# A change to a kernel

A Trainium2 kernel in raw Bass. Each change is traced through the code before it is run; then its result is given, and at the end why.

## The inputs

From the reference program:

~~~python
D_MODEL = 1024
BATCH = 1
SEQ = 256
DEPTH = 2
HEAD_DIM = 64
EPS = 1e-6
DA_HEADS = 4
DA_QK = HEAD_DIM
DA_V = 2 * HEAD_DIM
DA_WIDTH = DA_HEADS * DA_V
Q_BLOCK = 128
ROPE_THETA = 500000.0
ROT_DIM = HEAD_DIM // 4
SC_WIDTH = 256
SC_GROUPS = 4
CONV_W = 3
GLA_HEADS = 4
GLA_DK = 32
GLA_DV = 64
GLA_KW = GLA_HEADS * GLA_DK
GLA_VW = GLA_HEADS * GLA_DV
GLA_GATE_RANK = 16
GLA_GATE_TEMP = 16.0
GLA_CHUNK = 64
MIX_WIDTH = DA_WIDTH + SC_WIDTH + GLA_VW
IN_SIZES = (DA_HEADS * 2 * DA_QK, DA_HEADS * 2 * DA_QK, DA_WIDTH,
            SC_WIDTH, SC_WIDTH, SC_WIDTH,
            GLA_KW, GLA_KW, GLA_VW, GLA_VW, GLA_GATE_RANK)
IN_WIDTH = 3088
PEER_HEADS = 8
PEER_NKEYS = 128
PEER_EXPERTS = PEER_NKEYS * PEER_NKEYS
PEER_HALF = 128
PEER_QDIM = 2 * PEER_HALF
PEER_TOPK = 16
PEER_TOKEN_BLOCK = 128
GRID_W = 64
CTX_LEN = 256
N_MOD = 6
NORM_EPS = 1e-6
LN_EPS = 1e-5
A_WIDTH = 3 * D_MODEL // 4
A_HEAD_DIM = 64
A_HEADS = A_WIDTH // A_HEAD_DIM
A_RANK_W = 64
A_RANK_A = 64
def setup_inputs(seed=0):
    out = dict(first_inputs(seed))
    for name, value in second_inputs(seed + 1).items():
        if name != "x":
            out[name + "_2"] = value
    return out
def setup_inputs(seed=0):
    import zlib
    import numpy as np
    out = dict(_drawn_inputs(seed))
    spreads = {}
    factors = {'diff_norm': 2.687,
     'gla_norm': 3.771,
     'norm_ffn': 3.918,
     'l0_norm1_2': 4.778,
     'l0_w2_2': 7.631,
     'l0_a0_2': 4.387,
     'l0_lnx_g_2': 29.627,
     'l0_lnx_b_2': 29.146,
     'l0_norm2_2': 12.306,
     'l1_mod_b_2': 3.251,
     'l1_norm1_2': 8.0,
     'l1_q_norm_2': 8.0,
     'l1_k_norm_2': 8.0,
     'l1_dw_b_2': 64.0,
     'l1_cn_g_2': 64.0,
     'l1_cn_b_2': 64.0,
     'l1_norm2_2': 35.703,
     'norm_f_2': 7.949}
    for name, (base, spread) in spreads.items():
        noise = np.random.default_rng([zlib.crc32(name.encode()), seed]).standard_normal(out[name].shape)
        drawn = base * np.exp(spread * noise) if base else spread * noise
        out[name] = jnp.asarray(drawn.astype(out[name].dtype))
    for name, factor in factors.items():
        out[name] = (out[name] * factor).astype(out[name].dtype)
    return out
~~~

## The kernel

This version passes the check below. Parts that the changes do not touch are left out, as marked.

~~~python
from contextlib import ExitStack, contextmanager
from itertools import accumulate, chain
import numpy as np
import concourse.bass as bass
from concourse import mybir
F32 = mybir.dt.float32
U32 = mybir.dt.uint32
I32 = mybir.dt.int32
ALU = mybir.AluOpType
ACT = mybir.ActivationFunctionType
AX_X = mybir.AxisListType.X
P = 128
D = 1024
# ... lines 14 to 21 left out
PK_H, PK_KEYS, PK_TOP = 8, 128, 16
SLOTS = PK_H * PK_TOP
# ... lines 24 to 45 left out
    row, col = p[:, None] % CH, np.arange(CH)[None, :]
    upper, upper_eq = row < col, row <= col
    out["chunk_masks"] = np.concatenate([upper, upper_eq] * 2, axis=1)
    out["chunk_half"] = row // 16 == col // 16
    out["chunk_lower"] = (row > col) & (row // 16 == col // 16)
    out["chunk_eye"] = row == col
    out["chunk_of"] = p[:, None] // CH == np.arange(P // CH)[None, :]
    out["eye64"] = (p[:, None] % 64 == np.arange(64)[None, :])
    out["mean256"] = np.full((P, P), 1.0 / 256)
    pos = np.arange(SEQ)
    inv2 = f(10000.0) ** (-np.arange(0, 32, 2, dtype=f) / f(32))
    ang2 = np.stack([(pos // 64).astype(f)[:, None] * inv2, (pos % 64).astype(f)[:, None] * inv2], axis=1)
    for name, fn in (("axial_cos", np.cos), ("axial_sin", np.sin)):
        out[name] = fn(ang2.astype(np.float64)).reshape(2, P, 32).transpose(1, 0, 2).reshape(P, 64)
    out["reset"] = np.broadcast_to(np.arange(512) % CH != 0, (P, 512))
    n = np.arange(SEQ, dtype=np.float64)
    ang = 2 * np.pi * ((n[:, None] * n[None, :]) % SEQ) / SEQ
    out["dft_t_cos"] = (np.cos(ang) / 16).reshape(2, P, SEQ).transpose(1, 0, 2).reshape(P, -1)
    out["dft_t_sin"] = (np.sin(ang) / 16).reshape(2, P, SEQ).transpose(1, 0, 2).reshape(P, -1)
    c = p % 64
    angc = 2 * np.pi * ((c[:, None] * c[None, :]) % 64) / 64
    same = p[:, None] // 64 == p[None, :] // 64
    out["dft_c_cos"] = np.where(same, np.cos(angc) / 8, 0)
    out["dft_c_nsin"] = np.where(same, -np.sin(angc) / 8, 0)
    return {k: np.ascontiguousarray(v, dtype=f) for k, v in out.items()}
def layer_constants():
    rows = []
    for i in range(2):
        lam = 0.8 - 0.6 * np.exp(-0.3 * i)
        rows.append([lam, 1.0 - lam, i * EXPERTS])
    return np.ascontiguousarray(np.broadcast_to(np.array(rows, np.float32)[:, None, :], (2, P, 3)))
_n = [0]
@contextmanager
def stage(nc, *signals):
    _n[0] += 1
    with ExitStack() as s:
        sems = [s.enter_context(nc.semaphore(f"s{_n[0]}_{name}")) for name in signals]
        with nc.Block(f"stage{_n[0]}_{signals[0]}", no_gpsimd_drain=True) as block:
            yield (block, *sems)
        nums = sorted(x.num for x in sems)
        starts = [n for n in nums if n - 1 not in nums]
        for a in starts:
            nc.sync.sem_clear(range(a, min(n + 1 for n in nums if n >= a and n + 1 not in nums)))
        nc.all_engine_barrier(sem_only=True)
def linker(engine, sem):
    count = [0]
    def link(ins):
        count[0] += 1
        ins.then_inc(sem, 1)
        engine.wait_ge(sem, count[0])
    return link
def view(ap, *dims, off=0):
    return bass.AP(ap.tensor, ap.offset + off, [list(ap.ap[0])] + [list(d) for d in dims])
def bcast_row(row, n):
    return row.partition_broadcast(n)
class Core:
    def __init__(self, ps, tiles):
        self.ps = ps
        self.ident = tiles["ident"]
        self.ones64 = tiles["ones64"]
        self.headsel = tiles["headsel"]
        self.iota16 = tiles["iota16"]
        self.iota128 = tiles["iota128"]
        self.inv_freq = tiles["inv_freq"]
        self.chunk_masks = tiles["chunk_masks"]
        self.chunk_lower = tiles["chunk_lower"]
        self.chunk_half = tiles["chunk_half"]
        self.chunk_eye = tiles["chunk_eye"]
        self.chunk_of = tiles["chunk_of"]
        self.eye64 = tiles["eye64"]
        self.mean256 = tiles["mean256"]
        self.axial_cos = tiles["axial_cos"]
        self.axial_sin = tiles["axial_sin"]
        self.causal = self.reset = self.dft_t_cos = self.dft_t_sin = self.dft_c_cos = self.dft_c_nsin = None
MIXER_CONSTS = ("causal", "reset", "dft_t_cos", "dft_t_sin", "dft_c_cos", "dft_c_nsin")
def load_consts(nc, ctx, consts, names):
    tiles = {name: ctx.enter_context(nc.sbuf_tensor(f"c_{name}{_n[0]}", [P, consts[name].shape[1]], F32)) for name in names}
    with stage(nc, "consts_in") as (block, consts_in):
        @block.sync
        def _(sp):
            for name in names:
                sp.dma_start(tiles[name][:], consts[name]).then_inc(consts_in, 16)
            sp.wait_ge(consts_in, 16 * len(names))
# ... lines 129 to 136 stand in the diff
        G = s.enter_context(nc.sbuf_tensor(f"G{_n[0]}", [P, D], F32))
        MR = [[s.enter_context(nc.sbuf_tensor(f"MR{_n[0]}_{n}{m}", [P, D], F32)) for m in range(2)] for n in range(len(mods))]
        junk = s.enter_context(nc.sbuf_tensor(f"nj{_n[0]}", [P, D], F32))
        st = s.enter_context(nc.sbuf_tensor(f"st{_n[0]}", [P, 4, T], F32))
        with stage(nc, "gain_in", "early_in", "squares", "mean_sq", "root", "act_step", "dve_step", "normed", "turned", "turned_out") as (
                block, gain_in, early_in, squares, mean_sq, root, act_step, dve_step, normed, turned, turned_out):
            @block.sync
            def _(sp):
                sp.dma_start(G[:], bcast_row(gain, P)).then_inc(gain_in, 16)
                for n, rows in enumerate(mods):
                    for m in range(2):
                        sp.dma_start(MR[n][m][:], bcast_row(rows[m], P)).then_inc(gain_in, 16)
                for to, src in early:
                    sp.dma_start(to, src).then_inc(early_in, 16)
                if early:
                    sp.wait_ge(early_in, 16 * len(early))
            @block.scalar
            def _(act):
                link = linker(act, act_step)
                for t in range(T):
                    link(act.activation(junk[:], X[:, t, :], ACT.Square, accum_out=st[:, 0, t:t + 1]))
                act.sem_inc(squares, 1)
                act.wait_ge(mean_sq, 1)
                act.activation(st[:, 2, :], st[:, 1, :], ACT.Sqrt).then_inc(root, 1)
                if HT is not None:
                    for t in range(T):
                        for half in range(2):
                            act.wait_ge(turned, 2 * t + half + 1)
                            act.copy(HT[:, 4 * half:4 * half + 4, t * P:(t + 1) * P],
                                     c.ps[2 * t + half][:].rearrange("p (a b) -> p a b", a=4)).then_inc(turned_out, 1)
            @block.vector
            def _(dve):
                link = linker(dve, dve_step)
                dve.wait_ge(gain_in, 16 + 32 * len(mods))
                for n in range(len(mods)):
                    link(dve.scalar_tensor_tensor(MR[n][0][:], MR[n][0][:], 1.0, G[:], ALU.add, ALU.mult))
                dve.wait_ge(squares, 1)
                dve.tensor_scalar(st[:, 1, :], st[:, 0, :], 1.0 / D, EPS, ALU.mult, ALU.add).then_inc(mean_sq, 1)
                dve.wait_ge(root, 1)
                link(dve.reciprocal(st[:, 3, :], st[:, 2, :]))
                for t in range(T):
                    if mods:
                        link(dve.scalar_tensor_tensor(H[:, t, :], X[:, t, :], st[:, 3, t:t + 1],
                                                      MR[t // per][0][:], ALU.mult, ALU.mult))
                        dve.tensor_tensor(H[:, t, :], H[:, t, :], MR[t // per][1][:], ALU.add).then_inc(normed, 1)
                    else:
                        dve.scalar_tensor_tensor(H[:, t, :], X[:, t, :], st[:, 3, t:t + 1], G[:],
                                                 ALU.mult, ALU.mult).then_inc(normed, 1)
            @block.tensor
            def _(pe):
                if HT is None:
                    return
                for t in range(T):
                    pe.wait_ge(normed, t + 1)
                    for k in range(KT):
                        ins = pe.transpose(c.ps[2 * t + k // 4][:, (k % 4) * P:(k % 4 + 1) * P],
                                           H[:, t, k * P:(k + 1) * P], c.ident[:])
                        if k % 4 == 3:
                            ins.then_inc(turned, 1)
def load_all(sp, load, w_in, pairs, n_chunks, first):
    if first is not None:
        sp.sem_inc(w_in[0], 16)
    else:
        load(sp, 0, 0)
    if pairs:
        load(sp, 0, 1)
    if pairs > 1:
        with sp.Fori(1, pairs) as i:
            load(sp, i, 0)
            load(sp, i, 1)
    if pairs and n_chunks % 2:
        load(sp, pairs, 0)
def linear_stage(nc, c, W, n_chunks, width, lhs, T, put, rows=P, gate=None, first=None):
    kt = W.shape[1]
    pairs = n_chunks // 2
    nb = 2 if pairs else 1
    with ExitStack() as s:
        wb = [first if b == 0 and first is not None else s.enter_context(nc.sbuf_tensor(f"wb{_n[0]}_{b}", [P, kt, width], F32))
              for b in range(nb)]
        tmp = s.enter_context(nc.sbuf_tensor(f"gated{_n[0]}", [P, width], F32)) if gate else None
# ... lines 217 to 270 left out
def linear_t_stage(nc, c, W, n_chunks, blocks, HT, tokens, put, first=None):
# ... lines 272 to 274 left out
    with ExitStack() as s:
        wb = [first if b == 0 and first is not None else s.enter_context(nc.sbuf_tensor(f"wt{_n[0]}_{b}", [P, kt, width], F32))
# ... lines 277 to 352 left out
def in_order(*programs):
    heads = [[next(program, None), program] for program in programs]
    while any(tick is not None for tick, _ in heads):
        head = min((h for h in heads if h[0] is not None), key=lambda h: h[0])
# ... lines 357 to 359 left out
class Shares:
    def __init__(self, every):
# ... lines 362 to 365 left out
        self.vector_upto = [m + 1 - n for m, n in enumerate(self.tensor_upto)]
# ... lines 367 to 369 left out
class PeerRoom:
    def __init__(self, nc, scope, per_head, beside=None):
        def sb(name, n, dt=F32):
            return scope.enter_context(nc.sbuf_tensor(f"{name}{_n[0]}", [P, n], dt))
        self.nk = PK_H if per_head else 1
        self.slots = RING if beside is None else beside.ring
        ring = sb("ring", self.slots * D)
        self.ring = ring[:].rearrange("p (n d) -> p n d", d=D)
        self.operands = sb("operands", OPERANDS)[:] if beside is None else beside.region[:, 0:OPERANDS]
        self.lists = sb("lists", LISTS)[:]
        self.search_i = sb("search_i", 3 * PK_H * PK_TOP + 2 * SLOTS, U32)
        n = KT * PK_CHUNK * P
        if beside is None:
            self.pieces = [((2 * i, 2 * i + 2), ring[:, i * n:(i + 1) * n]) for i in range(4)]
            self.heads_before = {i: i // 2 + 2 for i in range(0, 16, 4)}
        else:
            self.pieces = [((0, 2), ring[:, 0:n]), ((2, 4), ring[:, n:2 * n]), ((4, 6), beside.region[:, OPERANDS:OPERANDS + n]),
                           ((6, 7), ring[:, 2 * n:2 * n + n // 2]), ((7, 8), beside.inputs[:, 0:n // 2])]
# ... lines 388 to 402 left out
def peer_early(nc, scope, w_q, keys, per_head, beside=None):
    room = PeerRoom(nc, scope, per_head, beside)
# ... lines 405 to 411 left out
def peer(nc, c, X, H, w_q, room, per_head, u, v, base, gate_row=None, beside=None):
    T = 2
    nk, ring, raw, HT, slots_n = room.nk, room.ring, room.raw, room.HT, room.slots
    shares = Shares(2 if beside is None else 3)
    with ExitStack() as s:
        def sb(name, shape, dt=F32):
            return s.enter_context(nc.sbuf_tensor(f"{name}{_n[0]}", shape, dt))
        QT = room.operand(2 * PK_H * T * P).rearrange("p (n t) -> p n t", n=2 * PK_H)
        KY = room.operand(2 * nk * P)
        sc = room.list_of(2 * PK_H * P)
        sc2 = room.list_of(2 * PK_H * P)
        top = room.list_of(2 * PK_H * PK_TOP).rearrange("p (n k) -> p n k", k=PK_TOP)
        top_f = room.list_of(2 * PK_H * PK_TOP).rearrange("p (n k) -> p n k", k=PK_TOP)
        best = room.list_of(PK_H * PK_TOP).rearrange("p (n k) -> p n k", k=PK_TOP)
        part_f = room.list_of(2 * SLOTS).rearrange("p (m n) -> p m n", m=2)
        row = room.list_of(SLOTS)
        top_i = room.search_i[:, 0:2 * PK_H * PK_TOP].rearrange("p (n k) -> p n k", k=PK_TOP)
        best_i = room.search_i[:, 2 * PK_H * PK_TOP:3 * PK_H * PK_TOP]
        part_i = room.search_i[:, 3 * PK_H * PK_TOP:].rearrange("p (m n) -> p m n", m=2)
        shift = sb("shift", [P, T, PK_H, PK_TOP])
        esum = sb("esum", [P, 2, PK_H])
# ... lines 433 to 442 left out
        names = [f"w_in{n}" for n in range(1, PIECES)] + [f"landed{k}" for k in range(slots_n)]
        others = () if beside is None else beside.SIGNALS
        with stage(nc, "keys_turned", "keys_out", "projected", "queries_out", "scored", "scores_out", "step", "shifted",
                   "exped", "decoded", "used", "tensor_used", "diag_ready", "gelu_done", "weighed", "sums_out",
                   *names, *others) as (
                block, keys_turned, keys_out, projected, queries_out, scored, scores_out, step, shifted,
                exped, decoded, used, tensor_used, diag_ready, gelu_done, weighed, sums_out, *sems):
            w_in, landed = (None, *sems[0:PIECES - 1]), sems[PIECES - 1:PIECES - 1 + slots_n]
            if beside is not None:
                beside.begin(sems[PIECES - 1 + slots_n:], projected, queries_out, scored, scores_out)
            ROWS = 2 * T * SLOTS
            LAST = shares.tensor_rows[-1] % SLOTS
            def tensor(pe):
# ... lines 456 to 460 left out
                def project(h):
# ... lines 462 to 465 left out
                    if h >= 4:
                        pe.wait_ge(queries_out, h - 3)
# ... lines 468 to 474 left out
                def score(p):
                    t, first, last = PARTS[p]
                    pe.wait_ge(queries_out, last)
# ... lines 478 to 495 left out
                for k, m in enumerate(shares.tensor_rows):
# ... lines 497 to 501 left out
                    pe.wait_ge(landed[m % slots_n], 16 * (m // slots_n + 1))
                    for half in range(2):
                        ins = pe.matmul(c.ps[SUM_BANKS[half]][:], diag[:, k % DIAGS, :],
                                        ring[:, m % slots_n, half * HALF_D:(half + 1) * HALF_D], start=(n == 1), stop=(n == LAST))
                    ins.then_inc(tensor_used, 1)
            def scalar(act):
                def queries(*heads):
                    for h in heads:
                        act.wait_ge(projected, h + 1)
                        act.copy(QT[:, 2 * h:2 * h + 2, :].rearrange("p a b -> p (a b)"), c.ps[h % 4][:]).then_inc(queries_out, 1)
                def scores(p):
# ... lines 513 to 516 left out
                    for i, bank in enumerate(PART_BANKS[p]):
                        ins = act.copy(sc[:, (2 * first + 4 * i) * P:(2 * first + 4 * i + 4) * P], c.ps[bank][:])
# ... lines 519 to 537 left out
                for t in range(T):
# ... lines 539 to 543 left out
                    act.wait_ge(used, shares.vector_upto[2 * t * SLOTS + SLOTS - 1])
                    act.activation(weight[:, t, :], dots[:, t, :], ACT.Gelu).then_inc(gelu_done, 1)
                    act.wait_ge(weighed, t + 1)
                    for k, m in enumerate(shares.tensor_rows):
# ... lines 548 to 550 left out
                        if n // shares.every >= DIAGS:
                            yield m - shares.every * DIAGS + 1
                        if k >= DIAGS:
                            act.wait_ge(tensor_used, k - DIAGS + 1)
                        act.activation(diag[:, k % DIAGS, :], c.ident[:], ACT.Copy, scale=weight[:, t, n:n + 1]).then_inc(diag_ready, 1)
            def vector(dve):
                steps = [0]
                def mark(ins):
                    ins.then_inc(step, 1)
                    steps[0] += 1
                    return steps[0]
                def top16(rows, width, out_v, out_i):
                    def at(buf, i):
                        return buf[:, i * width:(i + 1) * width]
                    for i in rows:
                        n = mark(dve.max(out_v[:, i, 0:8], at(sc, i)))
                        yield
                    dve.wait_ge(step, n)
                    for i in rows:
                        dve.max_index(out_i[:, i, 0:8], out_v[:, i, 0:8], at(sc, i))
                        yield
                    for i in rows:
                        n = mark(dve.match_replace(at(sc2, i), out_v[:, i, 0:8], at(sc, i), -3.0e38))
                        yield
                    dve.wait_ge(step, n)
                    for i in rows:
                        n = mark(dve.max(out_v[:, i, 8:16], at(sc2, i)))
                        yield
                    dve.wait_ge(step, n)
                    for i in rows:
                        n = mark(dve.max_index(out_i[:, i, 8:16], out_v[:, i, 8:16], at(sc2, i)))
                        yield
                    dve.wait_ge(step, n)
                def search(p):
                    t, first, last = PARTS[p]
                    nh = last - first
                    hs, rows = slice(first, last), slice(2 * first, 2 * last)
                    slots, off = slice(first * PK_TOP, last * PK_TOP), first * 2 * PK_TOP
                    cells = slice(first * 256, last * 256)
                    ns = nh * PK_TOP
                    dve.wait_ge(scores_out, p + 1)
                    yield from top16(range(2 * first, 2 * last), PK_KEYS, top, top_i)
                    dve.tensor_copy(top_f[:, rows], top_i[:, rows])
                    n = mark(dve.tensor_tensor(sc[:, cells].rearrange("p (h i j) -> p h i j", h=nh, i=PK_TOP),
                                               view(top, [32, nh], [1, PK_TOP], [0, PK_TOP], off=off),
                                               view(top, [32, nh], [0, PK_TOP], [1, PK_TOP], off=off + 16), ALU.add))
                    yield
                    dve.wait_ge(step, n)
                    yield from top16(range(first, last), PK_TOP * PK_TOP, best, best_i.rearrange("p (n k) -> p n k", k=PK_TOP))
                    dve.tensor_tensor(shift[:, t, hs], best[:, hs], view(best[:, hs], [PK_TOP, nh], [0, PK_TOP]),
                                      ALU.subtract).then_inc(shifted, 1)
                    yield
                    dve.tensor_scalar(part_i[:, 0, slots], best_i[:, slots], 4, None, ALU.logical_shift_right)
                    n = mark(dve.tensor_scalar(part_i[:, 1, slots], best_i[:, slots], 15, None, ALU.bitwise_and))
                    yield
                    dve.wait_ge(step, n)
                    n = mark(dve.tensor_copy(part_f[:, :, slots], part_i[:, :, slots]))
                    yield
                    for m in range(2):
                        dve.wait_ge(step, n)
                        n = mark(dve.tensor_tensor(sc[:, cells].rearrange("p (a b) -> p a b", b=16),
                                                   view(part_f[:, m, slots], [1, ns], [0, 16]),
                                                   view(c.iota16[:], [0, ns], [1, 16]), ALU.is_equal))
                        yield
                        dve.wait_ge(step, n)
                        n = mark(dve.tensor_tensor(sc2[:, cells].rearrange("p (h k a) -> p h k a", h=nh, a=16),
                                                   sc[:, cells].rearrange("p (h k a) -> p h k a", h=nh, a=16),
                                                   view(top_f, [32, nh], [0, PK_TOP], [1, 16], off=off + 16 * m), ALU.mult))
                        yield
                        dve.wait_ge(step, n)
                        n = mark(dve.tensor_reduce(e12[:, m, slots], sc2[:, cells].rearrange("p (a b) -> p a b", b=16),
                                                   AX_X, ALU.add))
                        yield
                    dve.wait_ge(step, n)
                    n = mark(dve.scalar_tensor_tensor(row[:, slots], e12[:, 0, slots], float(PK_KEYS), e12[:, 1, slots],
                                                      ALU.mult, ALU.add))
                    yield
                    dve.wait_ge(step, n)
                    if base is not None:
                        n = mark(dve.tensor_scalar(row[:, slots], row[:, slots], base, None, ALU.add))
                        yield
                        dve.wait_ge(step, n)
# ... lines 633 to 642 stand in the diff
                    sh = shift[:, t].rearrange("p a b -> p (a b)")
                    dve.wait_ge(exped, (3, 5)[t])
                    n = mark(dve.tensor_reduce(esum[:, 0, :], shift[:, t], AX_X, ALU.add))
                    yield
                    dve.wait_ge(step, n)
                    n = mark(dve.reciprocal(esum[:, 1, :], esum[:, 0, :]))
                    yield
                    dve.wait_ge(step, n)
                    n = mark(dve.tensor_tensor(gate[:].rearrange("p (a b) -> p a b", b=PK_TOP), shift[:, t],
                                               view(esum[:, 1, :], [1, PK_H], [0, PK_TOP]), ALU.mult))
                    yield
                    dve.wait_ge(step, n)
                    dve.wait_ge(gelu_done, t + 1)
                    dve.tensor_tensor(weight[:, t, :], weight[:, t, :], gate[:], ALU.mult).then_inc(weighed, 1)
                    yield
                def weighted(m):
                    t, _, n = row_of(m)
                    i = shares.vector_upto[m] - shares.vector_upto[(2 * t + 1) * SLOTS] + 1 - int(shares.on_tensor((2 * t + 1) * SLOTS))
                    to = acc[:, i % 2, :]
                    dve.wait_ge(landed[m % slots_n], 16 * (m // slots_n + 1))
                    if i <= 2:
                        dve.tensor_scalar(to, ring[:, m % slots_n, :], weight[:, t, n:n + 1], None,
                                          ALU.mult).then_inc(used, 1)
                    else:
                        dve.wait_ge(used, shares.vector_upto[m] - 2)
                        dve.scalar_tensor_tensor(to, ring[:, m % slots_n, :], weight[:, t, n:n + 1], to,
                                                 ALU.mult, ALU.add).then_inc(used, 1)
                def finish(t):
                    dve.wait_ge(used, shares.vector_upto[(2 * t + 2) * SLOTS - 1])
                    n = mark(dve.tensor_tensor(acc[:, 0, :], acc[:, 0, :], acc[:, 1, :], ALU.add))
                    yield
                    dve.wait_ge(step, n)
                    dve.wait_ge(tensor_used, shares.tensor_upto[(2 * t + 2) * SLOTS - 1])
                    for half in range(2):
                        cols = slice(half * HALF_D, (half + 1) * HALF_D)
                        ins = dve.tensor_tensor(acc[:, 0, cols], acc[:, 0, cols], c.ps[SUM_BANKS[half]][:], ALU.add)
                        if half == 0:
                            yield
                    ins.then_inc(sums_out, 1)
                    yield
                    dve.wait_ge(sums_out, t + 1)
                    if gate_row is not None:
                        n = mark(dve.tensor_tensor(acc[:, 0, :], acc[:, 0, :], gate_row, ALU.mult))
                        yield
                        dve.wait_ge(step, n)
                    n = mark(dve.tensor_tensor(X[:, t, :], X[:, t, :], acc[:, 0, :], ALU.add))
                    yield
                    dve.wait_ge(step, n)
                yield -1
                for b in range(KEY_BANKS):
                    dve.wait_ge(keys_turned, b + 1)
                    width = min(512, 2 * nk * P)
                    dve.tensor_copy(KY[:, b * 512:b * 512 + width], c.ps[4 + b][:, 0:width]).then_inc(keys_out, 1)
                for _ in search(0):
                    pass
                later = (chain(search(1), search(2)), iter(()))
                next_tile = (chain(search(3), search(4)), iter(()))
                finishing = iter(())
                for t in range(T):
                    weights = weigh(t)
                    for n in range(SLOTS):
                        yield 2 * t * SLOTS + n
                        dot(t, n)
                        take(later[t], 3)
                        if n >= 8:
                            take(finishing, 1)
                        if 100 <= n < 103:
                            take(weights, 1)
                    yield (2 * t + 1) * SLOTS
                    take(next_tile[t], 6)
                    for _ in weights:
                        pass
                    dve.wait_ge(weighed, t + 1)
                    for n in range(SLOTS):
                        m = (2 * t + 1) * SLOTS + n
                        if not shares.on_tensor(m):
                            if n:
                                yield m
                            weighted(m)
                            take(next_tile[t], 3)
# ... lines 723 to 729 left out
            def _(sp):
# ... lines 731 to 733 left out
                if beside is not None:
                    beside.sync(sp)
            @block.gpsimd
            def _(pool):
                for m in range(ROWS):
# ... lines 739 to 742 left out
                    if m < slots_n:
                        if m in room.heads_before:
                            pool.wait_ge(projected, room.heads_before[m])
                    elif shares.on_tensor(m - slots_n):
                        pool.wait_ge(tensor_used, shares.tensor_upto[m - slots_n])
                    else:
                        pool.wait_ge(used, shares.vector_upto[m - slots_n])
                    place = t * SLOTS + n
                    pool.indirect_dma_start(
                        out=ring[:, m % slots_n, :], out_offset=None, in_=(u, v)[table],
                        in_offset=bass.IndirectOffsetOnAxis(ap=idx_u[:, place:place + 1], axis=0),
                    ).then_inc(landed[m % slots_n], 16)
                pool.wait_ge(used, shares.vector_upto[ROWS - 1])
                pool.wait_ge(tensor_used, shares.tensor_upto[ROWS - 1])
                pool.dma_reset()
            @block.tensor
            def _(pe):
                in_order(tensor(pe), *(() if beside is None else (beside.tensor(pe), beside.tensor_chain(pe))))
            @block.scalar
            def _(act):
                in_order(scalar(act), *(() if beside is None else (beside.scalar(act),)))
            @block.vector
            def _(dve):
                in_order(vector(dve), *(() if beside is None else (beside.vector(dve), beside.vector_chain(dve))))
# ... lines 767 to 801 left out
def head_norm_stage(nc, buf, sq, st, n, width, gain, eps=EPS, out_scale=None):
    b3 = buf.rearrange("p (n w) -> p n w", n=n)
    s3 = sq.rearrange("p (n w) -> p n w", n=n)
    with stage(nc, "dve_step", "mean_sq", "root") as (block, dve_step, mean_sq, root):
        @block.vector
        def _(dve):
# ... lines 808 to 813 left out
            if out_scale is not None:
# ... lines 815 to 821 left out
def first_mixer(nc, c, I, L, X, scratch, consts, ROPE):
    T = 2
    def row(name):
        return I[name][L]
    with ExitStack() as mx:
        def sm(name, shape, dt=F32):
            return mx.enter_context(nc.sbuf_tensor(f"{name}_{L}", shape, dt))
        H = sm("fb_H", [P, T, D])
        LC = sm("LC", [P, 3])
        c.causal = load_consts(nc, mx, consts, ["causal"])["causal"]
        HT = sm("fb_HT", [P, KT, T * P])
# ... lines 833 to 836 left out
        with ExitStack() as s:
# ... lines 838 to 841 left out
            norm_stage(nc, c, X, T, row("norm_mix"), H, HT, early=early)
            linear_stage(nc, c, W, 8, IN1 // 8, lambda k, t: HT[:, k, t * P:(t + 1) * P], T,
                         lambda dve, col, t, psum: dve.tensor_copy(PR[:, t, bass.ds(col, IN1 // 8)], psum), first=first)
        differential_attention(nc, c, I, L, LC, ROPE, PR, H, MT)
# ... lines 846 to 848 left out
        gla(nc, c, I, L, PR, H, MT, scratch, (Wo_first[:], Wo[:, :, 0:512]))
# ... lines 850 to 852 left out
def first_peer(nc, c, I, L, X, beside=None):
    with ExitStack() as s:
        H = s.enter_context(nc.sbuf_tensor(f"Hp{_n[0]}", [P, 2, D], F32))
# ... lines 856 to 858 left out
        room, early = peer_early(nc, s, w_q, keys, False, beside)
        early.append((LC[:], I["layer_consts"][L]))
        norm_stage(nc, c, X, 2, I["norm_ffn"][L], H, room.HT, early=early)
        peer(nc, c, X, H, w_q, room, False, I["peer_u"].rearrange("l e d -> (l e) d"),
             I["peer_v"].rearrange("l e d -> (l e) d"), LC[:, 2:3], None, beside)
def differential_attention(nc, c, I, L, LC, ROPE, PR, O, MT):
    with ExitStack() as s:
        def sb(name, shape, dt=F32):
# ... lines 867 to 994 left out
        def sb(name, shape, dt=F32):
# ... lines 996 to 1133 left out
def product_keys(nc, c, I, w, X, seq, mod_row, layer, beside=None):
    Xq = X[:, 2 * seq:2 * seq + 2, :]
    with ExitStack() as s:
        H = s.enter_context(nc.sbuf_tensor(f"Hf{_n[0]}", [P, 2, D], F32))
        G2 = s.enter_context(nc.sbuf_tensor(f"G2{_n[0]}", [P, D], F32))
        room, early = peer_early(nc, s, w("pq"), [w("sk1"), w("sk2")], True, beside)
        early.append((G2[:], bcast_row(mod_row(seq, 5), P)))
        norm_stage(nc, c, Xq, 2, w("norm2"), H, room.HT, [(mod_row(seq, 4), mod_row(seq, 3))], early=early)
        peer(nc, c, Xq, H, w("pq"), room, True, w("pu"), w("pv"), None, G2[:], beside)
def last_mixer(nc, c, w, X, mod_row):
    with ExitStack() as mx:
        HT = mx.enter_context(nc.sbuf_tensor("last_HT", [P, KT, 4 * P], F32))
# ... lines 1146 to 1151 left out
        with ExitStack() as hs:
            H = hs.enter_context(nc.sbuf_tensor("last_H", [P, 4, D], F32))
            norm_stage(nc, c, X, 4, w("norm1"), H, HT, [(mod_row(q, 1), mod_row(q, 0)) for q in range(2)],
# ... lines 1155 to 1228 left out
def rwkv_prelude(nc, c, w, consts, X, seq, kept, mod_row):
    S_ = SEQ
    NB = A_BLK
    with ExitStack() as s:
        def sb(name, shape, dt=F32):
# ... lines 1234 to 1238 left out
        HT = sb("HT", [P, KT, S_])
        Z = sb("Z", [P, 21, S_])
        with ExitStack() as s2:
            first = s2.enter_context(nc.sbuf_tensor(f"pre{seq}_first", [P, KT, 3 * P], F32))
            with ExitStack() as s3:
                H = s3.enter_context(nc.sbuf_tensor(f"pre{seq}_H", [P, 2, D], F32))
                norm_stage(nc, c, X[:, 2 * seq:2 * seq + 2, :], 2, w("norm1"), H, HT, [(mod_row(seq, 1), mod_row(seq, 0))],
# ... lines 1246 to 1319 left out
class Recurrence:
# ... lines 1321 to 1324 left out
    Q_BANKS = (3, 0, 1, 2)
    def __init__(self, nc, scope, c, w, kept, seq, ring, units=range(len(UNITS))):
        self.c, self.w, self.kept, self.seq, self.ring = c, w, kept, seq, ring
# ... lines 1328 to 1337 left out
        before = self.at
# ... lines 1339 to 1358 left out
    def begin(self, sems, projected, queries_out, scored, scores_out):
# ... lines 1360 to 1364 left out
        self.peer_projected, self.peer_queries_out, self.peer_scored, self.peer_scores_out = projected, queries_out, scored, scores_out
# ... lines 1366 to 1375 left out
    def sync(self, sp):
        sp.wait_ge(self.peer_projected, PK_H)
# ... lines 1378 to 1386 left out
    def tensor(self, pe):
# ... lines 1388 to 1392 left out
        for u, (_, d, pair) in enumerate(self.units):
# ... lines 1394 to 1396 left out
            if u == 0:
                pe.wait_ge(self.peer_queries_out, PK_H)
# ... lines 1399 to 1438 left out
            def level(n, g):
# ... lines 1440 to 1445 left out
                for j, t, qp, q in self.chunks(g):
                    def times(bank, to, left, right):
                        return pe.matmul(c.ps[bank][qp, to:to + CH], CM[qp, j, left, :], CM[qp, j, right, :],
# ... lines 1449 to 1465 left out
            def times_all(bank, g, left, right, signal):
                for j, t, qp, q in self.chunks(g):
                    ins = pe.matmul(c.ps[bank][qp, t * P:(t + 1) * P], left(qp, j), right[qp, j, :], start=True, stop=True,
# ... lines 1469 to 1491 left out
            for q in range(4):
                qp = slice(CH * q, CH * (q + 1))
                bank = c.ps[self.Q_BANKS[q]]
                for t in range(4):
# ... lines 1496 to 1502 left out
                    for g in range(2):
                        pe.matmul(bank[side(g), m_to], UA[qp, 4 * g + t, side(1 - g)], tok[qp, t, 1, side(g)],
                                  start=True, stop=True, tile_position=(CH * q, 64 * g))
                    for g in range(2):
                        pe.matmul(bank[side(g), g_to], tok[qp, t, 1, side(g)], UA[qp, 4 * g + t, side(g)],
                                  start=True, stop=False, tile_position=(CH * q, 64 * g))
                    for g in range(2):
                        ins = pe.matmul(bank[side(g), g_to], tok[qp, t, 2, side(g)], tok[qp, t, 3, side(g)],
# ... lines 1511 to 1614 left out
    def vector(self, dve):
# ... lines 1616 to 1629 left out
        for u, (_, d, pair) in enumerate(self.units):
# ... lines 1631 to 1724 left out
            for q in range(4):
                yield at(72 + 2 * q)
                dve.wait_ge(self.q_done, 4 * u + q + 1)
                bank = c.ps[self.Q_BANKS[q]]
                dve.tensor_tensor(self.MTs[:, q:NC:4, :], self.MTs[:, q:NC:4, :], four(bank[:, 0:256]), ALU.add)
                dve.tensor_copy(self.Gs[:, q:NC:4, :], four(bank[:, 256:512])).then_inc(self.q_out, 1)
# ... lines 1731 to 1861 left out
        def sb(name, shape, dt=F32):
# ... lines 1863 to 2055 left out
def program(nc, I, consts, out, v_scratch, mod_dram):
# ... lines 2057 to 2062 left out
    with ExitStack() as ctx:
        ctx.enter_context(nc.allow_non_contiguous_dma(reason="columns of small vectors"))
        c = setup(nc, ctx, consts)
        X = ctx.enter_context(nc.sbuf_tensor("X", [P, 4, D], F32))
        with stage(nc, "x_in") as (block, x_in):
            @block.sync
            def _(sp):
                sp.dma_start(X[:, 2:4, :], I["x"].rearrange("b (t p) d -> p (b t) d", p=P)).then_inc(x_in, 16)
                sp.dma_start(X[:, 0:2, :], I["ctx"].rearrange("b (t p) d -> p (b t) d", p=P)).then_inc(x_in, 16)
# ... lines 2072 to 2106 left out
    arrays, I, consts = {}, {}, {}
# ... lines 2108 to 2110 left out
        return nc.dram_tensor(name, a.shape, mybir.dt.from_np(a.dtype), kind="ExternalInput").ap()
# ... lines 2112 to 2122 left out
~~~

## The check

Each version is built for the chip and then run in the instruction-level simulator with its race detector on. The run must end, and the outputs must be finite and agree with the reference within bounds. A version can fail by a data race, a semaphore race, a deadlock, NaN or inf, wrong values, a read of memory that it has not written, or a refusal by the build. The simulator fills memory that was never written with NaN and refuses most reads of bytes that still belong to an earlier tile. The race detector takes semaphore waits and drains, with what follows from them, as order. Queue order serves between TensorE's matmuls and transposes, except in the row-tile case below; on another engine it does not order a compute instruction's write after an earlier compute instruction's read, whatever the distance. It also counts as data races, when nothing orders them, two engines on one PSUM bank and 32-partition quadrant, reads included; two matmuls from different row tiles of one tiling mode into one bank and quadrant; and two Pool instructions in which different Q7 cores both read or both write the same 16 partitions, the cores being counted from each operand's start partition. A wait on an engine's compute instruction covers its earlier compute instructions. Most reads of SBUF or PSUM bytes last written under another tensor's name are refused, padding included.

## Change 1, to the kernel above

~~~diff
--- before.py
+++ after.py
@@ -129,8 +129,10 @@
     return tiles
 def setup(nc, ctx, consts):
     tiles = load_consts(nc, ctx, consts, [name for name in consts if name not in MIXER_CONSTS])
-    banks = [ctx.enter_context(nc.psum_tensor(f"bank{i}", [P, 512], F32)) for i in range(8)]
-    return Core(banks, tiles)
+    banks = ctx.enter_context(nc.psum_tensor("banks", [P, 8, 512], F32))
+    core = Core([banks[:, i, :] for i in range(8)], tiles)
+    core.two = [banks[:, 2 * i:2 * i + 2, :].rearrange("p a b -> p (a b)") for i in range(4)]
+    return core
 def norm_stage(nc, c, X, T, gain, H, HT, mods=(), early=()):
     per = T // max(len(mods), 1)
     with ExitStack() as s:
@@ -633,10 +635,15 @@
                     places = slice(t * SLOTS + first * PK_TOP, t * SLOTS + last * PK_TOP)
                     dve.tensor_copy(idx_u[:, places], row[:, slots]).then_inc(decoded, 1)
                     yield
+                spare = c.two[0:2] if beside is None else None
                 def dot(t, n):
                     m = 2 * t * SLOTS + n
+                    if m == slots_n:
+                        dve.wait_ge(queries_out, PK_H)
+                    if spare is not None and m >= slots_n:
+                        dve.wait_ge(used, shares.vector_upto[m] - 2)
                     dve.wait_ge(landed[m % slots_n], 16 * (m // slots_n + 1))
-                    dve.tensor_tensor_reduce(out=ring[:, m % slots_n, :], in0=ring[:, m % slots_n, :], in1=H[:, t, :],
+                    dve.tensor_tensor_reduce(out=ring[:, m % slots_n, :] if spare is None or m < slots_n else spare[m % 2], in0=ring[:, m % slots_n, :], in1=H[:, t, :],
                                              scale=1.0, scalar=0.0, op0=ALU.mult, op1=ALU.add,
                                              accum_out=dots[:, t, n:n + 1]).then_inc(used, 1)
                 def weigh(t):
~~~

### Trace

1. The hunks, in order.
- `setup`: eight `bank{i}` tensors of [128, 512] become one PSUM tensor `banks` [128, 8, 512]. `Core.ps` becomes a list of access patterns, and `core.two[i]` joins banks 2i and 2i+1 into 1024 columns.
- `peer`, `spare`: `c.two[0:2]` (banks 0-1 and 2-3) if `beside is None`, else None.
- `dot`: a wait on `queries_out` for 8 at `m == slots_n`, and a wait on `used` for `vector_upto[m] - 2` where `spare` is used.
- `dot`, output: for `m >= slots_n` the elementwise product goes to `spare[m % 2]` instead of its ring slot.

2. Space and shape. Before: 8 × 2048 B = 16384 B per partition. After: 8 × 512 × 4 = 16384 B, exactly the PSUM of a partition. Bank i starts at 2048·i, so every matmul output still stays in one bank.

3. Do the old uses accept an access pattern in place of a tensor? `c.ps[4 + b][:, 0:width]`, `c.ps[h % 4][:]`, `c.ps[2 * t + half][:].rearrange("p (a b) -> p a b", a=4)` and `bank[side(g), m_to]` slice two dimensions. `banks[:, i, :]` has two dimensions: partitions, and 512 columns at step 1. The partition step is now 4096 elements, one full row of the new tensor. `view` copies `ap.ap[0]` and `ap.offset`, so it would keep both. Merging `"p a b -> p (a b)"` over two adjacent banks is legal, since the outer step is 512 and the inner count is 512. No printed use needs a tensor handle.

4. Is the new output legal? The instruction is on VectorE, with both tensor inputs (`ring`, `H`) in SBUF and a PSUM output in fp32. The Trainium skill's PSUM page lets VectorE write 4-byte dtypes there. The one-bank limit it states is for a matmul output. For a VectorE write over two banks it gives no limit; the advanced page states that one instruction may read several banks. The shape is [128, 1024] on both sides, and `accum_out` stays in `dots`. Nothing printed refuses it.

5. Is the product ever read? The result used later is `dots[:, t, n:n + 1]`, read by the Gelu activation. `weighted` and the diagonal matmuls read ring slots after a fresh gather of a `v` row and a `landed` wait. The product is scratch in both versions.

6. Ring lifetime. For `m < slots_n` the product is still in place; afterwards the slot is only read. The gather for row m waits `pool.wait_ge(used, shares.vector_upto[m - slots_n])`, and the dot's `.then_inc(used, 1)` remains. The read is therefore complete before the slot is refilled. That closes the slot reuse.

7. Two writes into one spare pair. The plain ring likely has at least 16 slots, since `heads_before` has keys 0, 4, 8 and 12. Taking 16: m=16 writes pair 0, m=17 pair 1, m=18 pair 0 again. All first dots are vector rows, so `vector_upto[18] = 19` and the wait is for 17. Rows 0 to 16 are then done, row 16 included. At m=127 the wait is 126, which covers row 125. At m=256 (t=1, n=0) `vector_upto[256] - 2` leaves only the immediately preceding vector row open, a `weighted` row, so the last dots 126 and 127 are complete. At m=383 row 381 is covered. The write-after-write is ordered each time.

8. Can that `used` wait block? Before row m, VectorE has issued `vector_upto[m] - 1` increments of `used`, one more than needed. All come from the same in-order queue, so it cannot.

9. Banks 0-3 against projection. PE writes head h there and ScalarE evacuates it with `act.copy(QT..., c.ps[h % 4][:]).then_inc(queries_out, 1)`. Could a dot overtake head 7? `if m == slots_n: dve.wait_ge(queries_out, PK_H)` stops the first spare write until all eight copies are done. Each copy waited on its `projected`, so the matmuls are covered too. Later dots stand behind this wait in the VectorE queue.

10. Can the `queries_out` wait deadlock? Projection needs weights, PE, and ScalarE copies. With 16 slots, slot 12's gather already needs `projected` ≥ 8, and dot 12 precedes dot 16. The remaining ScalarE copies could be held only if ScalarE stood behind a later VectorE step. Search part 2 needs scores of heads up to the last, and `score` waits `queries_out, last`. The order of ScalarE's program is in left-out lines, so this is not fully provable. The wait also applies with `beside`, where it is only an extra delay unless that program feeds back. No printed line shows such a cycle.

11. Banks 0-3 against scores. `PART_BANKS` is left out. If tile 1's scores sat in banks 0-3 while tile 0's dots ran, the products would destroy them. Evidence from `Recurrence`: its first unit waits `pe.wait_ge(self.peer_queries_out, PK_H)`, and its `Q_BANKS = (3, 0, 1, 2)` covers those four banks. A wait on the queries alone is useful for banks that become free once the queries are out. Score signals are passed to it separately. The printed part points to scores in banks 4-7, without proving it.

12. Banks 0-3 against sums. `finish(0)` is taken from n=8 of tile 1's dots, and reads `c.ps[SUM_BANKS[half]]`. Dots 256 to 263 have by then written banks 0-3, so sums there would be lost. `SUM_BANKS` is left out as well. With `beside`, the recurrence cycles through all of 0-3 beside the same peer code, whose accumulation stays open across many rows. Sum banks shared with it would already clash in the passing kernel, so they lie in 4-7. The keys are in `4 + b`, copied before `search(0)`.

13. Bank conflicts with other engines. With projection finished, PE and ScalarE have no printed access to banks 0-3 in a plain peer stage. Search steps on VectorE work on SBUF. With `beside`, `spare` is None, so the recurrence's banks are untouched.

14. Stage end. Pool waits `used` for `vector_upto[ROWS - 1]` before it reaches the barrier. That count covers every spare write, so the next stage's writes to banks 0-3 are ordered. `queries_out` has only its eight ScalarE increments, and is cleared after the block. No new semaphore race appears.

15. Weighing. The riskiest access is the product written to `spare[m % 2]` in banks 0-3. Against projection it is closed by the `queries_out` wait at `m == slots_n`, and against itself by `used` ≥ `vector_upto[m] - 2`. What remains open is the unseen assignment of score and sum banks, and the printed recurrence argues for 4-7. The forecast is that this version passes; a clash in an unseen bank assignment would be the most likely way to fail.

Verdict before the run: it passes the check (chance of passing: 79 in 100).

### Result

The version passed the check.

## Why change 1 passed

A near version failed with a data race:

~~~text
RaceCondition: Single-core race (core 0)
WRITE(banks) without proper synchronization with prior op WRITE(banks) which is DVE instruction #389, but this WRITE is only synchronized with DVE instructions through #378.
Prior Instruction I-5035 : DVE TENSOR_TENSOR_REDUCE wait:S[s21_landed0]>=32 out=[dt.float32@banks_set:[[4096, 128], [1, 1024]], dt.float32@dots20_set+16:[[256, 128], [1, 1]]] in=[dt.float32@ring19_set:[[16384, 128], [1, 1024]], dt.float32@Hp19_set:[[2048, 128], [1, 1024]], 0, 1] isa_opcode=174 verify=True op_name=TENSOR_TENSOR_REDUCE rd1_en=True subdim=0 shape=CustomDveShape.TTSS imm2=0.0 row=1 perf_max=0 stateful=False 
[cut]
~~~

From that version to this one:

~~~diff
--- before.py
+++ after.py
@@ -636,11 +636,13 @@
                     dve.tensor_copy(idx_u[:, places], row[:, slots]).then_inc(decoded, 1)
                     yield
-                spare = c.two[0] if beside is None else None
+                spare = c.two[0:2] if beside is None else None
                 def dot(t, n):
                     m = 2 * t * SLOTS + n
                     if m == slots_n:
                         dve.wait_ge(queries_out, PK_H)
+                    if spare is not None and m >= slots_n:
+                        dve.wait_ge(used, shares.vector_upto[m] - 2)
                     dve.wait_ge(landed[m % slots_n], 16 * (m // slots_n + 1))
-                    dve.tensor_tensor_reduce(out=ring[:, m % slots_n, :] if spare is None or m < slots_n else spare, in0=ring[:, m % slots_n, :], in1=H[:, t, :],
+                    dve.tensor_tensor_reduce(out=ring[:, m % slots_n, :] if spare is None or m < slots_n else spare[m % 2], in0=ring[:, m % slots_n, :], in1=H[:, t, :],
                                              scale=1.0, scalar=0.0, op0=ALU.mult, op1=ALU.add,
                                              accum_out=dots[:, t, n:n + 1]).then_inc(used, 1)
~~~

The easiest place to break was the repeated write of a throwaway product into PSUM. In the near version every dot from `m == slots_n` on wrote the same `spare`, `c.two[0]`, with no wait of its own on the dot before: its `landed` wait reaches back only to row `m - slots_n`. Its message names DVE #389, a TENSOR_TENSOR_REDUCE writing 1024 columns of `banks` after `S[s21_landed0]>=32`. The ring row of 16384 elements gives 16 slots, and 16·(16//16+1) = 32, so #389 is row 16, the first spare write. The cut message does not name the second writer; row 17 is likely. It was synchronized with DVE only through #378.

Here `spare[m % 2]` alternates two pairs, and `dve.wait_ge(used, shares.vector_upto[m] - 2)` leaves at most the preceding vector row open. At m=18 the wait is 17, which covers rows 0 to 16. At m=256 only the last weighted row can be open, so dots 126 and 127 are done. The rule comes from the message and the stated check: queue order on VectorE does not order these writes, a semaphore wait does.

`dve.wait_ge(queries_out, PK_H)` keeps the first spare write behind the projection copies out of `c.ps[h % 4]`. Nothing later reads the product. The pass also fits score and sum banks outside 0-3, whose assignments are not printed. Behaviour on a chip: not run.

The trace in hindsight. The forecast was right. Step 7 decided it, and its numbers recount correctly: waits of 17 at m=18 and 126 at m=127. Step 12 undercounts: "Dots 256 to 263 have by then written banks 0-3", but `dot(t, n)` runs before `take(finishing, 1)`, so row 264 is issued too at n=8, and since `finish` yields once before it reads a sum bank, row 265 precedes that read if `take` advances one yield at a time. That `finishing` holds `finish(0)` there is itself in left-out lines. Steps 11 and 12 inferred score and sum banks from `Recurrence`, and step 10 left the ScalarE order open. The result is consistent with all three: no deadlock, no bank conflict and no wrong values in this run. It also settles, for this build, step 4's doubt about a VectorE write across two banks.

To carry over. When VectorE's discarded results are moved into a few shared PSUM buffers, check that each reuse waits on a count covering the buffer's previous write, with the wait's lag matched to the number of buffers, and that the banks' earlier users have finished.
